# A change to a kernel

A Trainium2 kernel in Tile for eight cores. Each change is traced through the code before it is run; then its result is given, and at the end why.

## The inputs

From the reference program:

~~~python
D_MODEL = 1024
BATCH = 1
SEQ = 512
DEPTH = 2
GRID_W = 64
QBLOCK = 128
NORM_EPS = 1e-6
ROPE_THETA = 10000.0
NEG_INF = -1e30
MLA_HEADS = 8
MLA_Q_RANK = 384
MLA_KV_RANK = 256
MLA_NOPE = 64
MLA_ROPE = 32
MLA_V = 64
DIL_PAIRS = ((128, 1), (512, 4), (2048, 16))
DIL_HALF = 64
DIL_SLOTS = 4
DIL_GROUPS = len(DIL_PAIRS)
DIL_HEADS = DIL_SLOTS * DIL_GROUPS
DIL_HEAD_DIM = 64
GQA_HEADS = 16
GQA_KV_HEADS = 4
GQA_HEAD_DIM = 64
FFN_HIDDEN = -(-8 * D_MODEL // (3 * 256)) * 256
IN_A = MLA_Q_RANK + MLA_KV_RANK + MLA_ROPE
IN_B = 3 * DIL_HEADS * DIL_HEAD_DIM
MIX_IN = IN_A + IN_B
MIX_OUT = MLA_HEADS * MLA_V + DIL_SLOTS * DIL_HEAD_DIM
N_EVEN = (DEPTH + 1) // 2
N_ODD = DEPTH // 2
kernel_name = "hybrid_mla_dilated_axial_gqa_encoder"
_drawn_inputs = setup_float32
def setup_float32(seed: int = 0) -> dict:
    key = jax.random.key(0)
    ks = jax.random.split(key, 18)
    f32 = jnp.float32
    def w(k, shape, fan_in):
        return jax.random.normal(k, shape, f32) * fan_in ** -0.5
    def gain(k, shape):
        return 1.0 + 0.02 * jax.random.normal(k, shape, f32)
    ne, no = N_EVEN, N_ODD
    return {
        "x": jax.random.normal(ks[0], (BATCH, SEQ, D_MODEL), f32),
        "mix_norm_ab": gain(ks[1], (ne, D_MODEL)),
        "w_in_ab": w(ks[2], (ne, D_MODEL, MIX_IN), D_MODEL),
        "mla_q_norm": gain(ks[3], (ne, MLA_Q_RANK)),
        "mla_kv_norm": gain(ks[4], (ne, MLA_KV_RANK)),
        "mla_w_uq": w(ks[5], (ne, MLA_Q_RANK, MLA_HEADS, MLA_NOPE + MLA_ROPE), MLA_Q_RANK),
        "mla_w_ukv": w(ks[6], (ne, MLA_KV_RANK, MLA_HEADS, MLA_NOPE + MLA_V), MLA_KV_RANK),
        "w_out_ab": w(ks[7], (ne, MIX_OUT, D_MODEL), MIX_OUT),
        "mix_norm_c": gain(ks[8], (no, D_MODEL)),
        "gqa_w_q": w(ks[9], (no, D_MODEL, GQA_HEADS * GQA_HEAD_DIM), D_MODEL),
        "gqa_w_kv": w(ks[10], (no, D_MODEL, 2 * GQA_KV_HEADS * GQA_HEAD_DIM), D_MODEL),
        "gqa_q_norm": gain(ks[11], (no, GQA_HEAD_DIM)),
        "gqa_k_norm": gain(ks[12], (no, GQA_HEAD_DIM)),
        "gqa_w_o": w(ks[13], (no, GQA_HEADS * GQA_HEAD_DIM, D_MODEL), GQA_HEADS * GQA_HEAD_DIM),
        "ffn_norm": gain(ks[14], (DEPTH, D_MODEL)),
        "ffn_w_in": w(ks[15], (DEPTH, D_MODEL, 2 * FFN_HIDDEN), D_MODEL),
        "ffn_w_out": w(ks[16], (DEPTH, FFN_HIDDEN, D_MODEL), FFN_HIDDEN),
        "final_norm": gain(ks[17], (D_MODEL,)),
    }
def setup_float32(seed=0):
    import zlib
    import numpy as np
    out = dict(_drawn_inputs(seed))
    spreads = {}
    factors = {'mix_norm_ab': 8.0,
     'mla_q_norm': 8.0,
     'mla_kv_norm': 8.0,
     'mix_norm_c': 8.0,
     'gqa_q_norm': 8.0,
     'gqa_k_norm': 8.0,
     'ffn_norm': 2.682,
     'final_norm': 2.87}
    for name, (base, spread) in spreads.items():
        noise = np.random.default_rng([zlib.crc32(name.encode()), seed]).standard_normal(out[name].shape)
        drawn = base * np.exp(spread * noise) if base else spread * noise
        out[name] = __import__('jax').numpy.asarray(drawn.astype(out[name].dtype))
    for name, factor in factors.items():
        out[name] = (out[name] * factor).astype(out[name].dtype)
    return out
def setup_inputs():
    return {k: jnp.asarray(v).astype(jnp.bfloat16) for k, v in setup_float32(0).items()}
~~~

## The kernel

This version passes the check below. Parts that the changes do not touch are left out, as marked.

~~~python
import numpy as np
import ml_dtypes
from concourse import bass, mybir
A = mybir.ActivationFunctionType
OP = mybir.AluOpType
AX = mybir.AxisListType
BF = mybir.dt.bfloat16
F16 = mybir.dt.float16
F32 = mybir.dt.float32
FR = mybir.dt.float32r
GROUP = [list(range(8))]
EPS = 1e-6
HID = 352
FFN = 2816
def input_shard_spec():
    return {}
def _mask_bias():
    t = np.zeros((8, 128, 2, 1024), np.float32)
    slopes = np.exp2(-8.0 * np.arange(1, 13) / 12)
    a = np.arange(256)
    for c in range(8):
        slot, par = c // 2, c % 2
        own, oth = 2 * a + par, 2 * a + 1 - par
        blocks = []
        for g, dil, keys in ((0, 1, own), (0, 1, oth), (1, 4, own), (2, 16, own)):
            d = np.abs(own[:, None] - keys[None, :])
            ok = (d % dil == 0) & (d // dil <= 64)
            blocks.append(np.where(ok, -slopes[g * 4 + slot] * d, -1e30))
        t[c] = np.concatenate(blocks, 1).reshape(2, 128, 1024).transpose(1, 0, 2)
    return t
def _angles(pos, dim):
    f = 10000.0 ** (-np.arange(0, dim, 2, dtype=np.float32) / np.float32(dim))
    ang = pos.astype(np.float32)[:, None] * f[None, :].astype(np.float32)
    return np.cos(ang).T, np.sin(ang).T
def _rope_local():
    c, s = _angles(np.arange(512), 32)
    t = np.zeros((8, 128, 64), np.float32)
    for core in range(8):
        sl = slice(core * 64, core * 64 + 64)
        t[core, 64:80], t[core, 80:96] = c[:, sl], c[:, sl]
        t[core, 96:112], t[core, 112:128] = -s[:, sl], s[:, sl]
    return t
def _rope_axial():
    tok = np.arange(512)
    cr, sr = _angles(tok // 64, 32)
    cc, sc = _angles(tok % 64, 32)
    cos = np.concatenate([cr, cr, cc, cc], 0)
    sin = np.concatenate([-sr, sr, -sc, sc], 0)
    sin = sin.reshape(2, 2, 16, 512)[:, ::-1].reshape(64, 512)
    return np.stack([np.concatenate([cos, cos], 0), np.concatenate([sin, sin], 0)], 1).astype(np.float32)
def _swap_matrix():
    m = np.zeros((128, 128), np.float32)
    for i in range(128):
        m[i ^ 16, i] = 1.0
    return m
def kernel(tc, ins, outs):
    nc = tc.nc
    V, S, G, T = nc.vector, nc.scalar, nc.gpsimd, nc.tensor
    bdt = ml_dtypes.bfloat16
    c_ident = nc.inline_tensor(np.eye(128, dtype=np.float32).astype(bdt), name="c_ident")
    c_swap = nc.inline_tensor(_swap_matrix().astype(bdt), name="c_swap")
    c_bias = nc.inline_tensor(_mask_bias(), name="c_bias")
    c_rope = nc.inline_tensor(_rope_local(), name="c_rope")
    c_axial = nc.inline_tensor(_rope_axial(), name="c_axial")
    x_d = ins["x"][0]
    def dma(out, in_, eng=None):
        return (eng or nc.sync).dma_start(out=out, in_=in_)
    from contextlib import ExitStack
    ET = mybir.EngineType
    DEP = mybir.DependencyInfo(mybir.DependencyClass.Sync, mybir.DependencyReason.DATA)
    def gate(d, on):
        if on is not None:
            tc.add_manual_dep(d.ins, on.ins.name, DEP, reason="dma pacing")
        return d
    with tc.sbuf_pool(name="cst", bufs=1) as cp, tc.sbuf_pool(name="wts", bufs=1) as wp, tc.sbuf_pool(
        name="act", bufs=1
    ) as ap, tc.sbuf_pool(name="wrk", bufs=2) as kp, tc.psum_pool(name="ps", bufs=1) as pp, ExitStack() as later:
        later.enter_context(tc.manual_schedule(engines={ET.PE, ET.Activation, ET.DVE, ET.SP}))
        l0_stack = ExitStack()
        zp = l0_stack.enter_context(tc.sbuf_pool(name="l0", bufs=1))
        def ps(name="ps", n=512, dt=F32, tag="ps", bufs=8):
            return pp.tile([128, n], dt, name=name, tag=tag, bufs=bufs)
        w_ab = ins["w_in_ab"][0]
        w_a = zp.tile([128, 8, 768], BF, name="w_a")
        def load_wa(i, n):
            dma(w_a[:, i : i + n, 0:672], w_ab[i * 128 : (i + n) * 128, 0:672].rearrange("(k p) n -> p k n", p=128))
        load_wa(0, 2)
        pid = nc.sync.partition_id()
        half = pid // 2
        par = pid % 2
        gn = cp.tile([16, 128], BF, name="gn")
        gn2 = cp.tile([48, 128], BF, name="gn2")
        identb = cp.tile([128, 128], BF, name="identb")
        dma(identb[:], c_ident[:, :], S)
        for r, n, src in (
            (0, 8, ins["mix_norm_ab"][0]),
            (8, 3, ins["mla_q_norm"][0]),
            (11, 2, ins["mla_kv_norm"][0]),
        ):
            dma(gn[r : r + n, :], src.rearrange("(k p) -> k p", p=128), S)
        S.preload_act_table_set("natural_log_exp_and_others")
        xl = zp.tile([64, 1024], BF, name="xl")
        dma(xl[:], x_d[bass.ds(pid * 64, 64), :])
        xt = []
        x4t = zp.tile([128, 4, 1024], BF, name="x4t", tag="xb")
        xv = x_d.rearrange("(a two) d -> two a d", two=2)
        for t in range(4):
            x_t = x4t[:, t, :]
            pr = par if t < 2 else 1 - par
            r0 = (t % 2) * 128
            dma(x_t, xv[bass.ds(pr, 1), r0 : r0 + 128, :].rearrange("o a d -> (o a) d"))
            xt.append(x_t)
        for i in (2, 4, 6):
            load_wa(i, 2)
        w_d = zp.tile([128, 8, 9, 64], BF, name="w_d")
        def load_wd(i):
            which, g = ((0, 0), (0, 1), (0, 2), (1, 1), (1, 2), (1, 0), (2, 0), (2, 1), (2, 2))[i]
            src = w_ab[:, bass.ds(672 + which * 768 + g * 256 + half * 64, 64)]
            dma(w_d[:, :, i, :], src.rearrange("(k p) n -> p k n", p=128))
        rope = cp.tile([128, 64], F32, name="rope")
        w_ukv = zp.tile([128, 2, 8, 128], BF, name="w_ukv")
        w_uq = zp.tile([128, 3, 8, 128], BF, name="w_uq")
        for i in range(4):
            load_wd(i)
        dma(rope[:], c_rope[bass.ds(pid, 1), :, :].rearrange("o p f -> (o p) f"))
        dma(w_ukv[:], ins["mla_w_ukv"][0].rearrange("(k p) h n -> p k h n", p=128))
        for i in range(4, 6):
            load_wd(i)
        for k in range(3):
            dma(w_uq[:, k, :, 0:96], ins["mla_w_uq"][0][k * 128 : k * 128 + 128])
        for i in range(6, 9):
            load_wd(i)
        for r, n, src in (
            (0, 8, ins["mix_norm_c"][0]),
            (8, 8, ins["ffn_norm"][0]),
            (16, 8, ins["ffn_norm"][1]),
            (24, 8, ins["final_norm"][:]),
        ):
            dma(gn2[r : r + n, :], src.rearrange("(k p) -> k p", p=128))
        for r, nm in ((32, "gqa_q_norm"), (33, "gqa_k_norm")):
            for e in range(2):
                dma(gn2[r : r + 1, e * 64 : e * 64 + 64], ins[nm][0].rearrange("(o p) -> o p", o=1))
        w_o = wp.tile([128, 8, 1024], BF, name="w_o", tag="w_o")
        axial = wp.tile([128, 2, 512], F32, name="axial")
        w_q = wp.tile([128, 8, 128], BF, name="w_q")
        w_k = wp.tile([128, 8, 64], BF, name="w_k")
        w_v = wp.tile([128, 8, 64], BF, name="w_v")
        swapm = cp.tile([128, 128], BF, name="swapm")
        def load_late(on):
            gate(dma(swapm[:], c_swap[:, :]), on)
            load_ffn_in(w_fi, 0, (0,))
            dma(axial[:], c_axial[:, :, :])
            dma(w_k[:], ins["gqa_w_kv"][0][:, bass.ds(half * 64, 64)].rearrange("(k p) n -> p k n", p=128))
            dma(w_q[:], ins["gqa_w_q"][0][:, bass.ds(pid * 128, 128)].rearrange("(k p) n -> p k n", p=128))
            dma(w_v[:], ins["gqa_w_kv"][0][:, bass.ds(256 + half * 64, 64)].rearrange("(k p) n -> p k n", p=128))
        def load_ffn_in(w, l, gus=range(2), on=None):
            for gu in gus:
                src = ins["ffn_w_in"][l][:, bass.ds(gu * FFN + pid * HID, HID)]
                gate(dma(w[:, :, gu, :], src.rearrange("(k p) n -> p k n", p=128)), on)
        def load_ffn_out(w, l, rr, on=None):
            r0, r1 = rr[0] * HID, rr[-1] * HID + HID
            src = ins["ffn_w_out"][l][r0:r1, 0:512].rearrange("(r h) n -> h r n", h=HID)
            for j in range(2):
                gate(dma(w[:, rr[0] : rr[-1] + 1, j, :], src[j * 128 : j * 128 + 128]), on if j == 0 else None)
            dma(w[0:96, rr[0] : rr[-1] + 1, 2, :], src[256:352])
        def load_ffn_part(w, l):
            dma(w[:, 0:2, :], ins["ffn_w_out"][l][bass.ds(pid * HID, 256), 512:1024].rearrange("(j p) n -> p j n", p=128))
            dma(w[0:96, 2, :], ins["ffn_w_out"][l][bass.ds(pid * HID + 256, 96), 512:1024])
        w_fi = wp.tile([128, 8, 2, HID], BF, name="w_fi", tag="w_fi")
        identf = cp.tile([128, 128], F32, name="identf")
        ident16 = cp.tile([128, 128], F16, name="ident16")
        onesb = cp.tile([128, 128], BF, name="onesb")
        V.memset(onesb[:], 1.0)
        onesf = cp.tile([128, 128], F32, name="onesf")
        V.memset(onesf[:], 1.0)
        onr = cp.tile([128, 128], FR, name="onr")
        V.tensor_copy(onr[:], onesf[:])
        onmean = cp.tile([128, 128], BF, name="onmean")
        V.memset(onmean[:], 1.0 / 1024)
        blk = cp.tile([128, 128], BF, name="blk")
        V.memset(blk[:], 0.0)
        V.memset(blk[0:64, 0:64], 1.0 / 64)
        V.memset(blk[64:128, 64:128], 1.0 / 64)
        r64 = cp.tile([128, 128], BF, name="r64")
        V.memset(r64[:], 1.0 / 64)
        on64 = cp.tile([64, 128], BF, name="on64")
        V.memset(on64[:], 1.0 / 64)
        eps1 = cp.tile([128, 1], F32, name="eps1")
        V.memset(eps1[:], EPS)
        zrow = cp.tile([1, 512], BF, name="zrow")
# ... lines 191 to 193 left out
        Vd = zp.tile([128, 8, 65], F16, name="Vd")
        V.memset(Vd[:, :, 64:65], 1.0)
        Vm = ap.tile([128, 4, 65], F16, name="Vm")
        G.memset(Vm[:, :, 64:65], 1.0)
        Vg = ap.tile([128, 4, 65], F16, name="Vg")
        G.memset(Vg[:, :, 64:65], 1.0)
        payq = zp.tile([128, 8, 2, 64], F16, name="payq")
        payk = zp.tile([128, 8, 3, 64], F16, name="payk")
        G.memset(payk[96:128, :, 0:2, :], 0.0)
        def keep_busy(n, rhs):
            o = ps("busy")
            for _ in range(n):
                T.matmul(o[:], lhsT=onesb[:], rhs=rhs, start=True, stop=True)
        keep_busy(9, onesb[:, 0:1].broadcast_to([128, 512]))
        gp = ps("gp", 512, BF)
        T.transpose(gp[:, 0:13], gn[0:13, :], identb[0:13, 0:13])
        gains = cp.tile([128, 16], F32, name="gains")
# ... lines 211 to 216 left out
        def rstd(out, in_, scale=1.0, eps=True):
            if eps:
                S.activation(out=out, in_=in_, func=A.Ln, scale=scale, bias=eps1[0 : out.shape[0], :])
            else:
                S.activation(out=out, in_=in_, func=A.Ln, scale=scale)
            return S.activation(out=out, in_=out, func=A.Exp, scale=-0.5)
        def bc(a, n):
            return a.unsqueeze(2).broadcast_to([a.shape[0], a.shape[1], n])
        def bc1(a, n):
            return a.unsqueeze(1).broadcast_to([a.shape[0], n, a.shape[1]])
        def zero_bank(o):
            T.matmul(o, lhsT=zrow[:, 0:128], rhs=zrow[:], start=True, stop=False)
        def scales(t, g0):
            sl = kp.tile([128, 2, 64], F32, name="sl")
            s2 = ap.tile([128, 64], F32, name="s2", tag="s2", bufs=2)
            gs = ap.tile([128, 8, 64], F32, name="gs", tag="gs", bufs=2)
            S.activation(out=sl[:, 0, :], in_=t, func=A.Ln, bias=onesf[:, 0:1])
            S.activation(out=sl[:, 1, :], in_=sl[:, 0, :], func=A.Exp, scale=-0.5)
            S.activation(out=s2[:], in_=sl[:, 0, :], func=A.Exp, scale=-1.0)
            def table():
                V.tensor_tensor(out=gs[:], in0=bc(gains2[:, g0 : g0 + 8], 64), in1=bc1(sl[:, 1, :], 8), op=OP.mult)
            return gs, s2, table
        msl = ap.tile([64, 1], F32, name="msl")
        junk = zp.tile([128, 1024], BF, name="junk", tag="Pd", bufs=2)
# ... lines 241 to 244 left out
        xg = zp.tile([128, 8, 64], F32, name="xg0")
        V.tensor_tensor(out=xg[:], in0=xlp[:].rearrange("p (k t) -> p k t", k=8), in1=bc(gains[:, 0:8], 64), op=OP.mult)
        xlh = zp.tile([128, 8, 64], BF, name="xlh")
        xll = zp.tile([128, 8, 64], BF, name="xll")
        S.copy(xlh[:], xg[:])
        V.tensor_tensor(out=xll[:], in0=xg[:], in1=xlh[:], op=OP.subtract)
        al = ap.tile([64, 1], F32, name="al")
        V.tensor_scalar(out=al[:], in0=msl[:], scalar1=1.0 / 1024, scalar2=EPS, op0=OP.mult, op1=OP.add)
        alhl = ap.tile([64, 2], BF, name="alhl")
        V.tensor_copy(alhl[:, 0:1], al[:])
        V.tensor_tensor(out=alhl[:, 1:2], in0=al[:], in1=alhl[:, 0:1], op=OP.subtract)
        ms = ap.tile([128, 4], F32, name="ms")
        def mean_sq(t):
            S.activation(out=junk[:], in_=xt[t], func=A.Square, accum_out=ms[:, t : t + 1])
        xh = zp.tile([128, 8, 512], BF, name="xh")
        xlo = zp.tile([128, 8, 512], BF, name="xlo")
        def x_transpose(k):
            xp = ps("xp", 512, BF)
            for t in range(4):
                T.transpose(xp[:, t * 128 : t * 128 + 128], xt[t][:, k * 128 : k * 128 + 128], identb[:])
            S.activation(out=xh[:, k, :], in_=xp[:], func=A.Copy, scale=gains[:, k : k + 1])
            V.scalar_tensor_tensor(out=xlo[:, k, :], in0=xp[:], scalar=gains[:, k : k + 1], in1=xh[:, k, :], op0=OP.mult, op1=OP.subtract)
# ... lines 267 to 276 left out
        zsq = zp.tile([128, 5, 64], FR, name="zsq")
        S.activation(out=zsq[:], in_=zv[:, 0:5, :], func=A.Square)
        mean_sq(0)
        zg = zp.tile([128, 5, 64], F32, name="zg")
        V.tensor_tensor(out=zg[:], in0=zv[:, 0:5, :], in1=bc(gains[:, 8:13], 64), op=OP.mult)
        junkv = zp.tile([128, 1024], BF, name="junkv", tag="Pd", bufs=2)
        def mean_sq_v(t):
            V.scalar_tensor_tensor(out=junkv[:], in0=xt[t], scalar=1.0, in1=xt[t], op0=OP.mult, op1=OP.mult, accum_out=ms[:, t : t + 1])
        QA = [zp.tile([128, 256], F16, name=f"QA{g}") for g in range(3)]
        KA = [zp.tile([128, 512 if g == 0 else 256], F16, name=f"KA{g}") for g in range(3)]
        KL = [zp.tile([128, 512 if g == 0 else 256], F16, name=f"KL{g}") for g in range(3)]
        for g in range(3):
            G.memset(KL[g][64:128, :], 0.0)
        def dproj_half(p, c, n, c0, j):
            lw = w_d[:, :, c : c + n, :].rearrange("p k c n -> p k (c n)")
            for k in range(8):
                T.matmul(p[0 : n * 64, 0:256], lhsT=lw[:, k, :], rhs=(xh, xlo)[j][:, k, c0 : c0 + 256], start=(k == 0 and j == 0), stop=(k == 7 and j == 1))
        def dproj_mm(c, n, c0):
            p = ps("dp")
            for j in range(2):
                dproj_half(p, c, n, c0, j)
            return p
        def dproj_out(p, tiles, c0):
            n = len(tiles)
            f = zp.tile([128, 256], F32, name="f", bufs=2)
            V.tensor_tensor(out=f[0 : n * 64, :], in0=p[0 : n * 64, 0:256], in1=rs[0 : n * 64, c0 : c0 + 256], op=OP.mult)
            cs = slice(c0, c0 + 256)
            for i, (w, g) in enumerate(tiles):
                sl = slice(i * 64, i * 64 + 64)
                if w == 0:
                    S.mul(QA[g][0:64, :], f[sl, :], 0.125)
                    V.scalar_tensor_tensor(out=QA[g][64:128, :], in0=f[sl, :], scalar=0.125, in1=QA[g][0:64, :], op0=OP.mult, op1=OP.subtract)
                else:
                    ot = slice(64 - i * 64, 128 - i * 64)
                    S.copy(KA[g][sl, cs], f[sl, :])
                    gate((V if g == 2 else G).tensor_tensor(out=KL[g][0:64, cs], in0=f[sl, :], in1=KA[g][sl, cs], op=OP.subtract), gq if g < 2 else None)
                    if g == 0:
                        S.copy(KA[g][ot, cs], f[sl, :])
                    else:
                        gate(G.tensor_copy(KA[g][ot, cs], KA[g][sl, cs]), gq)
        p1 = ps("dp")
        dproj_half(p1, 0, 2, 0, 0)
        st = ps("st")
        for l in range(2):
            T.matmul(st[:, 0:64], lhsT=alhl[:, l : l + 1].broadcast_to([64, 128]), rhs=identb[0:64, 0:64], start=l == 0, stop=l == 1)
        for i, (m0, m1) in enumerate(((0, 3), (3, 5))):
            o = st[:, 64 + i * 64 : 128 + i * 64]
# ... lines 324 to 327 left out
        rz = ap.tile([128, 3, 64], F32, name="rz")
        se = ap.tile([128, 3, 64], F32, name="se")
# ... lines 330 to 332 left out
        kr = zp.tile([128, 3, 64], F32, name="kr")
        V.tensor_tensor(out=kr[64:128, 0, :], in0=zv[64:128, 5, :], in1=rope[64:128, :], op=OP.mult)
        V.tensor_tensor(out=kr[64:96, 1, :], in0=kr[64:96, 0, :], in1=kr[96:128, 0, :], op=OP.add)
# ... lines 336 to 339 left out
        V.tensor_tensor(out=zg[:, 0:3, :], in0=zg[:, 0:3, :], in1=bc1(rz[:, 1, :], 3), op=OP.mult)
        V.tensor_tensor(out=zg[:, 3:5, :], in0=zg[:, 3:5, :], in1=bc1(rz[:, 2, :], 2), op=OP.mult)
        ch = zp.tile([128, 5, 64], F16, name="ch")
        cl = zp.tile([128, 5, 64], F16, name="cl")
        V.tensor_copy(ch[:], zg[:])
        V.tensor_tensor(out=cl[:], in0=zg[:], in1=ch[:], op=OP.subtract)
        V.tensor_tensor(out=kr[64:96, 2, :], in0=kr[64:96, 1, :], in1=rz[64:96, 0, :], op=OP.mult)
        chd = zp.tile([128, 2, 2, 64], F16, name="chd")
        S.copy(chd[:], ch[:, 3:5, :].unsqueeze(2).broadcast_to([128, 2, 2, 64]))
        krb = bc1(kr[64:96, 2, :], 8)
        S.copy(payk[64:96, :, 0, :], krb)
        mean_sq_v(2)
        V.tensor_tensor(out=payk[64:96, :, 1, :], in0=krb, in1=payk[64:96, :, 0, :], op=OP.subtract)
        SC = float(np.float32(96.0) ** np.float32(-0.5))
        ropes = zp.tile([128, 64], F32, name="ropes")
# ... lines 355 to 359 left out
        kv_ = kps[:].rearrange("p (h t) -> p h t", t=64)
        for h in range(8):
            for k in range(2):
                for j, cc in enumerate((ch, cl)):
                    T.matmul(kv_[0:64, h, :], lhsT=w_ukv[:, k, h, 0:64], rhs=cc[:, 3 + k, :], start=(k == 0 and j == 0), stop=(k == 1 and j == 1))
        vps = ps("vps")
        for k in range(2):
            T.matmul(vps[:], lhsT=chd[:, k].rearrange("p e t -> p (e t)"), rhs=w_ukv[:, k, :, 64:128], start=k == 0, stop=k == 1)
        S.copy(payk[0:64, :, 0, :], kv_[0:64])
        V.tensor_tensor(out=payk[0:64, :, 1, :], in0=kv_[0:64], in1=payk[0:64, :, 0, :], op=OP.subtract)
        S.copy(payk[:, :, 2, :], vps[:].rearrange("p (h d) -> p h d", d=64))
        mean_sq_v(3)
        xres = ap.tile([128, 8, 64], F32, name="xres", tag="xres", bufs=2)
        S.copy(xres[:], xlp[:].rearrange("p (k t) -> p k t", k=8))
        rcol = ap.tile([128, 4], F32, name="rcol")
        rstd(rcol[:], ms[:], scale=1.0 / 1024)
        rhl = ap.tile([128, 2, 4], BF, name="rhl")
        V.tensor_copy(rhl[:, 0, :], rcol[:])
        V.tensor_tensor(out=rhl[:, 1, :], in0=rcol[:], in1=rhl[:, 0, :], op=OP.subtract)
        R5q = zp.tile([128, 2, 8, 64], F16, name="R5q")
        R5k = zp.tile([128, 3, 8, 64], F16, name="R5k")
        R2 = ap.tile([128, 2, 8, 64], F16, name="R2")
        pay2 = ap.tile([128, 8, 64], F16, name="pay2")
        R2m = R2[0:64, 0]
        R2d = R2[64:128, 1, :, 0:32]
        c0_stack = ExitStack()
        cc0 = c0_stack.enter_context(tc.collective(replica_groups=GROUP, shared_outs=[R5q[0:96], R5k[:], R2m, R2d], sems=4))
        def send(cc, i, out, in_, **kw):
            inc = cc.remote_dma_broadcast_einops(out, in_, remote_sem=cc.sems[i], **kw)
            cc.wait_inc(cc.sems[i], inc, acquire=[out])
# ... lines 390 to 397 left out
        for t in range(4):
            for l in range(2):
                T.matmul(rsp[:, t * 128 : t * 128 + 128], lhsT=rhl[:, l, t : t + 1].broadcast_to([128, 128]), rhs=identb[:], start=l == 0, stop=l == 1)
        rs = zp.tile([128, 512], F32, name="rs")
        S.copy(rs[:], rsp[:])
        p3 = dproj_mm(4, 2, 0)
        p4 = dproj_mm(5, 1, 256)
        qr = zp.tile([128, 2, 8, 64], F32, name="qr", tag="sb", bufs=2)
        V.tensor_tensor(out=qr[64:128, 0], in0=qv[64:128], in1=bc1(ropes[64:128, :], 8), op=OP.mult)
        S.mul(payq[0:64, :, 0, :], qv[0:64], SC)
        V.tensor_tensor(out=qr[64:96, 1], in0=qr[64:96, 0], in1=qr[96:128, 0], op=OP.add)
        S.copy(payq[64:96, :, 0, :], qr[64:96, 1])
        V.scalar_tensor_tensor(out=payq[0:64, :, 1, :], in0=qv[0:64], scalar=SC, in1=payq[0:64, :, 0, :], op0=OP.mult, op1=OP.subtract)
        gq = V.tensor_tensor(out=payq[64:96, :, 1, :], in0=qr[64:96, 1], in1=payq[64:96, :, 0, :], op=OP.subtract)
        send(cc0, 0, R5q[0:96], payq[0:96], rearrange="R p S a t -> S p a R t")
        bias = zp.tile([128, 2, 1024], F32, name="bias", tag="xb")
        gate(dma(bias[:], c_bias[bass.ds(pid, 1)].rearrange("o p t n -> (o p) t n")), gq)
        dproj_out(p1, ((0, 0), (0, 1)), 0)
        dproj_out(p2, ((0, 2), (1, 1)), 0)
        dproj_out(p3, ((1, 2), (1, 0)), 0)
        dproj_out(p4, ((1, 0),), 256)
        for t in range(4):
            vp = ps("vp")
            n = 192 if t < 2 else 64
            for k in range(8):
                T.matmul(vp[:, 0:n], lhsT=xh[:, k, t * 128 : t * 128 + 128], rhs=w_d[:, k, 6:9, :].rearrange("p g n -> p (g n)")[:, 0:n], start=k == 0, stop=k == 7)
            S.activation(out=Vd[:, t, 0:64], in_=vp[:, 0:64], func=A.Copy, scale=rcol[:, t : t + 1])
            if t < 2:
                for g in (1, 2):
                    S.activation(out=Vd[:, 2 + 2 * g + t, 0:64], in_=vp[:, g * 64 : g * 64 + 64], func=A.Copy, scale=rcol[:, t : t + 1])
        def scores(terms, nmx, t):
            sp = ps("sp")
            for i, (l, r) in enumerate(terms):
                T.matmul(sp[:], lhsT=l, rhs=r, start=i == 0, stop=i == len(terms) - 1)
            V.tensor_reduce(out=nmx[:, t : t + 1], in_=sp[:], axis=AX.X, op=OP.max, negate=True)
            return sp
        def probs(sp, nmx, P, t):
            return S.activation(out=P[:, t, :], in_=sp[:], func=A.Exp, bias=nmx[:, t : t + 1])
        def transpose_pair(P, PT, i, copy):
            tp = ps("tp", 1024, F16)
            for tt in range(2):
                for kt in range(4):
                    c = (tt * 4 + kt) * 128
                    T.transpose(tp[:, c : c + 128], P[:, i * 2 + tt, kt * 128 : kt * 128 + 128], ident16[:])
            copy(PT[:, i], tp[:].rearrange("p (t k q) -> p t k q", t=2, k=4))
        def pv(lhs, v_of, nt, nk, on):
            op_ = ps("op")
            ov = op_[:, 0 : nt * 65].rearrange("p (t d) -> p t d", d=65)
            for t in range(nt):
                for i in range(nk):
                    T.matmul(ov[:, t, :], lhsT=lhs(t, i), rhs=v_of(i), start=i == 0, stop=i == nk - 1)
            rin = kp.tile([128, 4], F32, name="rin")
            def finish():
                V.reciprocal(out=rin[:, 0:nt], in_=ov[:, :, 64])
                V.tensor_tensor(out=on, in0=ov[:, :, 0:64], in1=bc(rin[:, 0:nt], 64), op=OP.mult)
            return finish
        def m5(b, t=None, n=96):
            v = (R5q[0:n, b] if b < 2 else R5k[0:n, b - 2]).rearrange("p r t -> p (r t)")
            return v if t is None else v[:, t * 128 : t * 128 + 128]
        mxd = ap.tile([128, 2, 2], F32, name="mxd")
        PTd = zp.tile([128, 8, 256], BF, name="PTd")
        def dil_scores(t):
            qs = slice(t * 128, t * 128 + 128)
            P = zp.tile([128, 1024], BF, name="Pd", bufs=2)
            sb = zp.tile([128, 1024], F32, name="sb", tag="sb", bufs=2)
            for b in range(2):
                sp = ps("spd")
                for i, kk in enumerate((KA, KL)):
                    if b == 0:
                        T.matmul(sp[:], lhsT=QA[0][:, qs], rhs=kk[0][:], start=i == 0, stop=i == 1)
                    else:
                        T.matmul(sp[:, 0:256], lhsT=QA[1][:, qs], rhs=kk[1][:], start=i == 0, stop=i == 1)
                if b == 1:
                    for i, kk in enumerate((KA, KL)):
                        T.matmul(sp[:, 256:512], lhsT=QA[2][:, qs], rhs=kk[2][:], start=i == 0, stop=i == 1)
                cs = slice(b * 512, b * 512 + 512)
                V.tensor_tensor_reduce(
                    out=sb[:, cs], in0=sp[:], in1=bias[:, t, cs], scale=-1.0, scalar=3.0e38 if b == 0 else mxd[:, t, 0:1],
                    op0=OP.add, op1=OP.min, accum_out=mxd[:, t, b : b + 1],
                )
            return P, sb
        def dil_exp(t, P, sb):
            S.activation(out=P[:], in_=sb[:], func=A.Exp, scale=-1.0, bias=mxd[:, t, 1:2])
        def dil_transpose(t, P, copy):
            tp = ps("tp", 1024, BF)
            for kt in range(8):
                T.transpose(tp[:, kt * 128 : kt * 128 + 128], P[:, kt * 128 : kt * 128 + 128], identb[:])
            copy(PTd[:, :, t * 128 : t * 128 + 128], tp[:].rearrange("p (k q) -> p k q", q=128))
        nmx = kp.tile([128, 4], F32, name="nmx")
        P = zp.tile([128, 4, 512], F16, name="P")
        PT = zp.tile([128, 2, 2, 4, 128], F16, name="PT")
        sps = [scores([(m5(0, t), m5(2)), (m5(0, t), m5(3)), (m5(1, t), m5(2))], nmx, t) for t in range(4)]
        for t in range(4):
            gp0 = probs(sps[t], nmx, P, t)
            if t == 0:
                load_late(gp0)
        pd = [dil_scores(0)]
        transpose_pair(P, PT, 0, S.copy)
        pd.append(dil_scores(1))
        dil_exp(0, *pd[0])
        gp2 = ps("gp2", 512, BF)
        T.transpose(gp2[:, 0:34], gn2[0:34, :], identb[0:34, 0:34])
        gains2 = cp.tile([128, 40], F32, name="gains2")
        V.tensor_copy(gains2[:, 0:34], gp2[:, 0:34])
        transpose_pair(P, PT, 1, V.tensor_copy)
        dil_exp(1, *pd[1])
        for t in range(2):
            dil_transpose(t, pd[t][0], V.tensor_copy)
        sc0 = scales(se[:, 0, :], 8)
        r5v = R5k[:, 2].rearrange("p (j e) t -> p j e t", e=2)
# ... lines 508 to 510 left out
        onm = kp.tile([128, 4, 64], F16, name="onm")
        fm = pv(lambda t, i: PT[:, t // 2, t % 2, i, :], lambda i: Vm[:, i, :], 4, 4, onm[:])
        fm()
        ond = kp.tile([128, 2, 64], F16, name="ond")
        fd = pv(lambda t, i: PTd[:, i, t * 128 : t * 128 + 128], lambda i: Vd[:, i, :], 2, 8, ond[:])
        fd()
        otm = ps("otm", 512, F16)
        for t in range(4):
            T.transpose(otm[0:64, t * 128 : t * 128 + 128], onm[:, t, :], ident16[:])
        V.tensor_copy(pay2[0:64], otm[0:64, :].rearrange("p (s i) -> p s i", i=64))
        send(cc0, 2, R2m, pay2[0:64], rearrange="R p S f -> S p R f")
        otd = ps("otd", 512, F16)
        for t in range(2):
            T.transpose(otd[0:64, t * 128 : t * 128 + 128], ond[:, t, :], ident16[:])
        payd = ap.tile([128, 8, 32], F16, name="payd")
        gm = V.tensor_copy(payd[64:128], otd[0:64, 0:256].rearrange("p (s i) -> p s i", i=32))
        send(cc0, 1, R2d, payd[64:128], rearrange="R p S f -> S p R f")
        sc0[2]()
        c0_stack.close()
        w_fo = wp.tile([128, 8, 3, 512], BF, name="w_fo", tag="w_fo")
        load_ffn_in(w_fi, 0, (1,), on=gq)
        dma(w_o[64:128, 0:4, :], ins["w_out_ab"][0][512:768, :].rearrange("(s p) n -> p s n", p=64))
        dma(w_o[0:64, :, :], ins["w_out_ab"][0][0:512, :].rearrange("(r p) n -> p r n", p=64))
        load_ffn_out(w_fo, 0, range(0, 2))
        load_ffn_out(w_fo, 0, range(2, 4), on=gm)
        def halves(hf):
            return slice(hf * 4, hf * 4 + 4)
        def stage_out(x_old, quarters, sc=None, cc=None, xa=None):
            x = ap.tile([128, 8, 64], F32, name="xres", tag="xres", bufs=2)
            sq = kp.tile([128, 8, 64], BF, name="sq")
            for q in range(4):
                ks = slice(q * 2, q * 2 + 2)
                ov = quarters(q)
                V.tensor_tensor(out=x[:, ks], in0=ov, in1=x_old[:, ks], op=OP.add)
                if cc:
                    xo = ap.tile([128, 2, 64], F16, name="xo", tag=f"xo{q}")
                    V.tensor_tensor(out=xo[:], in0=x[:, ks], in1=sc[0][:, ks], op=OP.mult)
                    send(cc, q, xa[q][:], xo[:], repeat="R p k t -> S p k R t")
                if q % 2:
                    S.activation(out=sq[:, halves(q // 2)], in_=x[:, halves(q // 2)], func=A.Square)
            return x, sq
        def quarter_bank(name):
            return ps(name)[:, 0:128].rearrange("p (m t) -> p m t", t=64)
        def attn_out(lhs, rhs, first=None):
            def quarter(q):
                o = quarter_bank("oproj")
                for m in (q * 2, q * 2 + 1):
                    for r in range(8):
                        i = T.matmul(o[:, m % 2, :], lhsT=lhs(r, m), rhs=rhs(r), start=r == 0, stop=r == 7)
                        if first and m == 0 and r == 0:
                            first(i)
                return o
            return quarter
        def mean_square(sq):
            mp = ps("mp")
            for k in range(8):
                T.matmul(mp[:, 0:64], lhsT=onmean[:], rhs=sq[:, k, :], start=k == 0, stop=k == 7)
            return mp
        def ratio2(mp, s2):
            q2 = kp.tile([128, 64], F32, name="q2")
            V.scalar_tensor_tensor(out=q2[:], in0=mp[:, 0:64], scalar=EPS, in1=s2[:], op0=OP.add, op1=OP.mult)
            return q2
        def columns(xa):
            return [xa[k // 2][:, k % 2].rearrange("p r t -> p (r t)") for k in range(8)]
        ovd = [ps(f"oprojd{i}")[:, 0:256].rearrange("p (m t) -> p m t", t=64) for i in range(2)]
        for m in range(8):
            for s in range(4):
                T.matmul(
                    ovd[m // 4][:, m % 4, :].rearrange("p (i e) -> p e i", e=2), lhsT=w_o[64:128, s, m * 128 : m * 128 + 128],
                    rhs=R2[64:128, 1, 2 * s : 2 * s + 2, 0:32], start=s == 0, stop=s == 3,
                )
        xd = ap.tile([128, 8, 64], F32, name="xres", tag="xres", bufs=2)
        for hf in range(2):
            V.tensor_tensor(out=xd[:, halves(hf)], in0=ovd[hf], in1=xres[:, halves(hf)], op=OP.add)
        l0_stack.close()
        l1p = later.enter_context(tc.sbuf_pool(name="l1", bufs=1, reuse_waits="tile"))
        def xhalves():
            return [l1p.tile([128, 2, 8, 64], F16, name="xall", tag=f"xall{q}", bufs=2) for q in range(4)]
        def open_ffn():
            xa = xhalves()
            hp = [l1p.tile([128, 8, 64], F16, name="hp", tag=f"hp{j}") for j in range(3)]
            rc = [l1p.tile([128, 8, 64], F16, name="rc", tag=f"rc{j}") for j in range(3)]
            ra = l1p.tile([128, 8, 64], F32, name="ra", tag="ra")
            stack = ExitStack()
            cc = stack.enter_context(
                tc.collective(replica_groups=GROUP, shared_outs=[t[:] for t in xa] + [rc[j][0 : NJ[j]] for j in range(3)] + [ra[:]], sems=8)
            )
            return stack, cc, xa, hp, rc, ra
        NJ = (128, 128, 96)
        def ffn(opened, sq, s2, g_next, w_fi, w_fo, w_fp, mid, extra=None):
            stack, cc, xa, hp, rc, ra = opened
            xk = columns(xa)
            sc = None
            rall = ra[:].rearrange("p r t -> p (r t)")
            for j in range(3):
# ... lines 606 to 610 left out
                for c, (p, gu, k) in enumerate(order):
                    i = T.matmul(p[0:n, :], lhsT=w_fi[:, k, gu, j * 128 : j * 128 + n], rhs=xk[k], start=k == 0, stop=k == 7)
                    if j == 0 and c == 3:
                        mp = mean_square(sq)
                        q2 = ratio2(mp, s2)
                        rl = kp.tile([128, 64], F32, name="rl")
                        i = rstd(rl[:], q2[:], eps=False)
                        send(cc, 7, ra[:], rl[:], repeat="R p t -> S p R t")
                        if g_next is not None:
                            sc = scales(mp[:, 0:64], g_next)
                        S.preload_act_table_set("silu_and_others")
                        mid(i)
                g1 = l1p.tile([128, 512], F32, name="g1", bufs=2)
                V.tensor_tensor(out=g1[0:n, :], in0=pg[0:n, :], in1=rall[0:n], op=OP.mult)
                sg = l1p.tile([128, 512], F32, name="sg", bufs=2)
# ... lines 626 to 635 left out
            def out(cc, base, rb):
                pb = [l1p.tile([128, 8, 2, 64], F16, name="pb", tag=f"pb{i}") for i in range(2)]
# ... lines 638 to 650 left out
                def terms(j, q):
                    n = NJ[j]
                    for m in (q * 2, q * 2 + 1):
                        for r in range(8):
                            T.matmul(oq[q][:, m % 2, :], lhsT=w_fo[0:n, r, j, m * 128 : m * 128 + 128], rhs=rc[j][0:n, r, :], start=False, stop=(j == 2 and m % 2 == 1 and r == 7))
                for o in oq:
                    T.matmul(o, lhsT=zrow[:, 0:128], rhs=zrow[:, 0:128], start=True, stop=False)
# ... lines 658 to 660 left out
                def quarter(q):
                    if q < 2:
                        terms(2, q)
                        return oq[q]
                    o = quarter_bank("osum")
                    for r in range(8):
                        T.matmul(o, lhsT=ident16[:], rhs=rb[q - 2][:, r, :], start=r == 0, stop=r == 7)
                    return o
                return quarter
            return sc, out
        opened = open_ffn()
        tq = l1p.tile([128, 2, 512], F32, name="tq")
        tk = l1p.tile([64, 2, 512], F32, name="tk")
        sw16 = cp.tile([128, 128], F16, name="sw16")
        ii = cp.tile([64, 2, 2, 64], F16, name="ii")
        kA = l1p.tile([128, 512], F16, name="kA")
        qA = l1p.tile([128, 512], F16, name="qA")
        def prep1():
            V.tensor_scalar(out=tk[:], in0=axial[0:64], scalar1=gains2[0:64, 33:34], scalar2=None, op0=OP.mult)
            V.tensor_scalar(out=tq[:], in0=axial[:], scalar1=gains2[:, 32:33], scalar2=0.125, op0=OP.mult, op1=OP.mult)
            G.tensor_copy(sw16[:], swapm[:])
            for e in range(2):
                G.tensor_copy(ii[:, 0, e, :], identb[0:64, 0:64])
                G.tensor_copy(ii[:, 1, e, :], swapm[0:64, 0:64])
        x1, sq1 = stage_out(
            xd, attn_out(lambda r, m: w_o[0:64, r, m * 128 : m * 128 + 128], lambda r: R2[0:64, 0, r, :]), sc0, opened[1], opened[2]
        )
        prep1()
        keep_busy(3, w_fi[:, 0].rearrange("p g n -> p (g n)")[:, 0:512])
        w_o1 = wp.tile([128, 8, 1024], BF, name="w_o1", tag="w_o")
        w_fp = l1p.tile([128, 3, 512], BF, name="w_fp", tag="w_fp", bufs=2)
        def load_o1(i, on=None):
            gate(dma(w_o1[:, i * 4 : i * 4 + 4], ins["gqa_w_o"][0][i * 512 : i * 512 + 512].rearrange("(r p) n -> p r n", p=128)), on)
        def mid0(i):
            load_ffn_out(w_fo, 0, range(4, 6), on=i)
            load_ffn_out(w_fo, 0, range(6, 8))
            load_ffn_part(w_fp, 0)
            load_o1(0)
        sc1, out0 = ffn(opened, sq1, sc0[1], 0, w_fi, w_fo, w_fp, mid0)
        R3 = ap.tile([128, 8, 64], F16, name="R3")
        pay3 = ap.tile([128, 8, 64], F16, name="pay3")
        xa = xhalves()
        qa = l1p.tile([128, 8, 64], BF, name="qa")
        rb = [l1p.tile([128, 8, 128], F16, name="rb", tag=f"rb{i}") for i in range(2)]
        c1_stack = ExitStack()
        cc1 = c1_stack.enter_context(tc.collective(replica_groups=GROUP, shared_outs=[t[:] for t in xa + rb] + [R3[:], qa[:]], sems=8))
        x2, sq2 = stage_out(x1, out0(cc1, 6, rb), sc1, cc1, xa)
        xk = columns(xa)
        keep_busy(2, w_o1[:, 0, 0:512])
        kp_, qp = ps("kp1"), ps("qp1")
        def k_mm(ks):
            for k in ks:
                i = T.matmul(kp_[0:64, :], lhsT=w_k[:, k, :], rhs=xk[k], start=k == 0, stop=k == 7)
            return i
        def q_mm(ks):
            for k in ks:
                T.matmul(qp[:], lhsT=w_q[:, k, :], rhs=xk[k], start=k == 0, stop=k == 7)
        k_mm((0, 1))
        q_mm((0, 1))
        mp2 = mean_square(sq2)
        q2_ = ratio2(mp2, sc1[1])
        qhl = kp.tile([128, 64], BF, name="qhl")
        V.tensor_scalar(out=qhl[0:64, :], in0=q2_[0:64, :], scalar1=EPS, scalar2=None, op0=OP.mult)
        g1 = V.scalar_tensor_tensor(out=qhl[64:128, :], in0=q2_[64:128, :], scalar=EPS, in1=qhl[0:64, :], op0=OP.mult, op1=OP.subtract)
        send(cc1, 5, qa[:], qhl[:], repeat="R p t -> S p R t")
        sc2 = scales(mp2[:, 0:64], 16)
        k_mm((2, 3))
        q_mm((2,))
        k_mm((4, 5))
        k_mm((6, 7))
        q_mm((3, 4, 5))
        eq = qa[:].rearrange("p r t -> p (r t)")
        w_fi1 = wp.tile([128, 8, 2, HID], BF, name="w_fi", tag="w_fi")
        load_ffn_in(w_fi1, 1, on=g1)
        load_o1(1)
        w_fo1 = wp.tile([128, 8, 3, 512], BF, name="w_fo", tag="w_fo")
        w_fp1 = l1p.tile([128, 3, 512], BF, name="w_fp", tag="w_fp", bufs=2)
        load_ffn_out(w_fo1, 1, range(0, 2))
        vp = ps("vp1")
        def values(ts):
            for t in ts:
                for k in range(8):
                    T.matmul(vp[:, t * 64 : t * 64 + 64], lhsT=xk[k][:, t * 128 : t * 128 + 128], rhs=w_v[:, k, :], start=k == 0, stop=k == 7)
        def square(p, n):
            sq = l1p.tile([128, 512], BF, name="sq1", bufs=2)
            S.activation(out=sq[0:n, :], in_=p[0:n, :], func=A.Square)
            return sq
        def stat_mm(sq, n, on):
            mp = ps("mp1")
            T.matmul(mp[:], lhsT=on, rhs=sq[0:n, :], start=True, stop=False)
            T.matmul(mp[:], lhsT=r64[:], rhs=eq, start=False, stop=True)
            return mp
        def stat(mp, half):
            r = l1p.tile([128, 512], F32, name="r1", bufs=2)
            S.activation(out=r[:], in_=mp[:], func=A.Ln)
            half()
            S.activation(out=r[:], in_=r[:], func=A.Exp, scale=-0.5)
            return r
        def tables(p, n, tab):
            ab = l1p.tile([128, 2, 512], F16, name="ab", bufs=2)
            V.tensor_tensor(out=ab[0:n], in0=bc1(p[0:n, :], 2), in1=tab[:], op=OP.mult)
            return ab
        def rotate(ab, n, ia, ib):
            rp = ps("rp")
            T.matmul(rp[:], lhsT=ia, rhs=ab[0:n, 0, :], start=True, stop=False)
            T.matmul(rp[:], lhsT=ib, rhs=ab[0:n, 1, :], start=False, stop=True)
            return rp
        sqk = square(kp_, 64)
        abk = tables(kp_, 64, tk)
        mpk = stat_mm(sqk, 64, on64[:])
        q_mm((6, 7))
        sqq = []
        rk = stat(mpk, lambda: sqq.append(square(qp, 128)))
        krp = rotate(abk, 64, ii[:, 0].rearrange("p e n -> p (e n)"), ii[:, 1].rearrange("p e n -> p (e n)"))
        abq = tables(qp, 128, tq)
        rq = stat(stat_mm(sqq[0], 128, blk[:]), lambda: None)
        values((0, 1, 2))
        vq = ps("vq")
        for t in range(4):
            T.matmul(vq[:, t : t + 1], lhsT=eq[:, t * 128 : t * 128 + 128], rhs=r64[:, 0:1], start=True, stop=True)
        rcv = kp.tile([128, 4], F32, name="rcv")
        S.activation(out=rcv[:], in_=vq[:, 0:4], func=A.Ln, scale=1.0 / EPS)
        S.activation(out=rcv[:], in_=rcv[:], func=A.Exp, scale=-0.5)
        V.tensor_tensor(out=kA[0:64, :], in0=krp[0:64, :], in1=rk[0:64, :], op=OP.mult)
        qrp = rotate(abq, 128, ident16[:], sw16[:])
        values((3,))
        V.tensor_tensor(out=qA[:], in0=qrp[:], in1=rq[:], op=OP.mult)
# ... lines 788 to 790 left out
        on2 = kp.tile([128, 4, 2, 64], F16, name="on2")
        nmx1 = [kp.tile([128, 4], F32, name="nmx") for _ in range(2)]
        P1 = [l1p.tile([128, 4, 512], F16, name="P", tag=f"P{h}") for h in range(2)]
        PT1 = [l1p.tile([128, 2, 2, 4, 128], F16, name="PT", tag=f"PT{h}") for h in range(2)]
        sp1 = [[None] * 4 for _ in range(2)]
        def sc(h, t):
            sl = slice(h * 64, h * 64 + 64)
            sp1[h][t] = scores([(qA[sl, t * 128 : t * 128 + 128], kA[sl, :])], nmx1[h], t)
        def pr(h, t):
            probs(sp1[h][t], nmx1[h], P1[h], t)
        def pv1(h):
            return pv(lambda t, i: PT1[h][:, t // 2, t % 2, i, :], lambda i: Vg[:, i, :], 4, 4, on2[:, :, h, :])
# ... lines 803 to 823 left out
        for t in range(4):
            T.transpose(ot3[:, t * 128 : t * 128 + 128], on2[:, t].rearrange("p e d -> p (e d)"), ident16[:])
        keep_busy(4, w_o1[:, 0, 0:512])
        V.tensor_copy(pay3[:], ot3[:].rearrange("p (s i) -> p s i", i=64))
        send(cc1, 4, R3[:], pay3[:], rearrange="R p S f -> S p R f")
        c1_stack.close()
        opened = open_ffn()
        x3, sq3 = stage_out(
            x2, attn_out(lambda r, m: w_o1[:, r, m * 128 : m * 128 + 128], lambda r: R3[:, r, :]), sc2, opened[1], opened[2]
        )
        keep_busy(2, w_o1[:, 0, 0:512])
        def mid1(i):
            load_ffn_out(w_fo1, 1, range(2, 4), on=i)
            load_ffn_part(w_fp1, 1)
            load_ffn_out(w_fo1, 1, range(4, 6))
            load_ffn_out(w_fo1, 1, range(6, 8))
        _, out1 = ffn(opened, sq3, sc2[1], None, w_fi1, w_fo1, w_fp1, mid1)
        yall = [l1p.tile([64, 8, 256], BF, name=f"yall{q}") for q in range(4)]
        rb = [l1p.tile([128, 8, 128], F16, name="rb", tag=f"rb{i}") for i in range(2)]
        f_stack = ExitStack()
        cc = f_stack.enter_context(tc.collective(replica_groups=GROUP, shared_outs=[t[:] for t in yall + rb], sems=6))
        x4, sq = stage_out(x3, out1(cc, 4, rb))
        yt = l1p.tile([64, 4, 256], BF, name="yt")
        xg_ = kp.tile([128, 8, 64], F32, name="xg_")
        mp = ps("mp")
        for hf in range(2):
            V.tensor_tensor(out=xg_[:, halves(hf)], in0=x4[:, halves(hf)], in1=bc(gains2[:, 24 + hf * 4 : 28 + hf * 4], 64), op=OP.mult)
        for k in range(8):
            T.matmul(mp[0:64, 0:1], lhsT=sq[:, k, :], rhs=onmean[:, 0:1], start=k == 0, stop=k == 7)
        rf = kp.tile([64, 1], F32, name="rf")
        rstd(rf[:], mp[0:64, 0:1])
        ov_ = outs[0][0].rearrange("(r p) (q f) -> q p r f", p=64, q=4)
        for q in range(4):
# ... lines 857 to 861 left out
            else:
                V.tensor_scalar(out=yt[:, q, :], in0=yp[0:64, 0:256], scalar1=rf[:], scalar2=None, op0=OP.mult)
            send(cc, q, yall[q][:], yt[:, q, :], repeat="R p f -> S p R f")
        f_stack.close()
# ... lines 866 to 868 left out
~~~

## The check

Each version is built for the chip and then run in the instruction-level simulator with its race detector on. The run must end, and the outputs must be finite and agree with the reference within bounds. A version can fail by a data race, a semaphore race, a deadlock, NaN or inf, wrong values, a read of memory that it has not written, or a refusal by the build. The simulator fills memory that was never written with NaN and refuses most reads of bytes that still belong to an earlier tile. Tile gives a tile its slot at its first write; tiles of one tag take their slots in the order in which the code first writes them, while other ready work may be reordered; a deadlock over slots is found when the kernel is built.

## Change 1, to the kernel above

~~~diff
--- before.py
+++ after.py
@@ -75,7 +75,7 @@
     with tc.sbuf_pool(name="cst", bufs=1) as cp, tc.sbuf_pool(name="wts", bufs=1) as wp, tc.sbuf_pool(
         name="act", bufs=1
     ) as ap, tc.sbuf_pool(name="wrk", bufs=2) as kp, tc.psum_pool(name="ps", bufs=1) as pp, ExitStack() as later:
-        later.enter_context(tc.manual_schedule(engines={ET.PE, ET.Activation, ET.DVE, ET.SP}))
+        later.enter_context(tc.manual_schedule(engines={ET.PE, ET.Activation, ET.DVE, ET.SP, ET.Pool}))
         l0_stack = ExitStack()
         zp = l0_stack.enter_context(tc.sbuf_pool(name="l0", bufs=1))
         def ps(name="ps", n=512, dt=F32, tag="ps", bufs=8):
@@ -141,15 +141,12 @@
             for e in range(2):
                 dma(gn2[r : r + 1, e * 64 : e * 64 + 64], ins[nm][0].rearrange("(o p) -> o p", o=1))
         w_o = wp.tile([128, 8, 1024], BF, name="w_o", tag="w_o")
-        axial = wp.tile([128, 2, 512], F32, name="axial")
+        axial = wp.tile([64, 2, 512], F32, name="axial")
         w_q = wp.tile([128, 8, 128], BF, name="w_q")
         w_k = wp.tile([128, 8, 64], BF, name="w_k")
         w_v = wp.tile([128, 8, 64], BF, name="w_v")
         swapm = cp.tile([128, 128], BF, name="swapm")
-        def load_late(on):
-            gate(dma(swapm[:], c_swap[:, :]), on)
-            load_ffn_in(w_fi, 0, (0,))
-            dma(axial[:], c_axial[:, :, :])
+        def load_kvq():
             dma(w_k[:], ins["gqa_w_kv"][0][:, bass.ds(half * 64, 64)].rearrange("(k p) n -> p k n", p=128))
             dma(w_q[:], ins["gqa_w_q"][0][:, bass.ds(pid * 128, 128)].rearrange("(k p) n -> p k n", p=128))
             dma(w_v[:], ins["gqa_w_kv"][0][:, bass.ds(256 + half * 64, 64)].rearrange("(k p) n -> p k n", p=128))
@@ -167,6 +164,7 @@
             dma(w[:, 0:2, :], ins["ffn_w_out"][l][bass.ds(pid * HID, 256), 512:1024].rearrange("(j p) n -> p j n", p=128))
             dma(w[0:96, 2, :], ins["ffn_w_out"][l][bass.ds(pid * HID + 256, 96), 512:1024])
         w_fi = wp.tile([128, 8, 2, HID], BF, name="w_fi", tag="w_fi")
+        bias = zp.tile([128, 2, 1024], F32, name="bias", tag="xb")
         identf = cp.tile([128, 128], F32, name="identf")
         ident16 = cp.tile([128, 128], F16, name="ident16")
         onesb = cp.tile([128, 128], BF, name="onesb")
@@ -371,6 +369,9 @@
         mean_sq_v(3)
         xres = ap.tile([128, 8, 64], F32, name="xres", tag="xres", bufs=2)
         S.copy(xres[:], xlp[:].rearrange("p (k t) -> p k t", k=8))
+        dma(bias[:], c_bias[bass.ds(pid, 1)].rearrange("o p t n -> (o p) t n"))
+        dma(swapm[:], c_swap[:, :])
+        load_ffn_in(w_fi, 0, (0,))
         rcol = ap.tile([128, 4], F32, name="rcol")
         rstd(rcol[:], ms[:], scale=1.0 / 1024)
         rhl = ap.tile([128, 2, 4], BF, name="rhl")
@@ -410,8 +411,12 @@
         V.scalar_tensor_tensor(out=payq[0:64, :, 1, :], in0=qv[0:64], scalar=SC, in1=payq[0:64, :, 0, :], op0=OP.mult, op1=OP.subtract)
         gq = V.tensor_tensor(out=payq[64:96, :, 1, :], in0=qr[64:96, 1], in1=payq[64:96, :, 0, :], op=OP.subtract)
         send(cc0, 0, R5q[0:96], payq[0:96], rearrange="R p S a t -> S p a R t")
-        bias = zp.tile([128, 2, 1024], F32, name="bias", tag="xb")
-        gate(dma(bias[:], c_bias[bass.ds(pid, 1)].rearrange("o p t n -> (o p) t n")), gq)
+        w_fo = wp.tile([128, 8, 3, 512], BF, name="w_fo", tag="w_fo")
+        load_ffn_in(w_fi, 0, (1,), on=gq)
+        dma(w_o[64:128, 0:4, :], ins["w_out_ab"][0][512:768, :].rearrange("(s p) n -> p s n", p=64))
+        dma(w_o[0:64, :, :], ins["w_out_ab"][0][0:512, :].rearrange("(r p) n -> p r n", p=64))
+        load_ffn_out(w_fo, 0, range(0, 2))
+        dma(axial[:], c_axial[0:64, :, :])
         dproj_out(p1, ((0, 0), (0, 1)), 0)
         dproj_out(p2, ((0, 2), (1, 1)), 0)
         dproj_out(p3, ((1, 2), (1, 0)), 0)
@@ -489,8 +494,6 @@
         sps = [scores([(m5(0, t), m5(2)), (m5(0, t), m5(3)), (m5(1, t), m5(2))], nmx, t) for t in range(4)]
         for t in range(4):
             gp0 = probs(sps[t], nmx, P, t)
-            if t == 0:
-                load_late(gp0)
         pd = [dil_scores(0)]
         transpose_pair(P, PT, 0, S.copy)
         pd.append(dil_scores(1))
@@ -527,11 +530,6 @@
         send(cc0, 1, R2d, payd[64:128], rearrange="R p S f -> S p R f")
         sc0[2]()
         c0_stack.close()
-        w_fo = wp.tile([128, 8, 3, 512], BF, name="w_fo", tag="w_fo")
-        load_ffn_in(w_fi, 0, (1,), on=gq)
-        dma(w_o[64:128, 0:4, :], ins["w_out_ab"][0][512:768, :].rearrange("(s p) n -> p s n", p=64))
-        dma(w_o[0:64, :, :], ins["w_out_ab"][0][0:512, :].rearrange("(r p) n -> p r n", p=64))
-        load_ffn_out(w_fo, 0, range(0, 2))
         load_ffn_out(w_fo, 0, range(2, 4), on=gm)
         def halves(hf):
             return slice(hf * 4, hf * 4 + 4)
@@ -676,8 +674,9 @@
         kA = l1p.tile([128, 512], F16, name="kA")
         qA = l1p.tile([128, 512], F16, name="qA")
         def prep1():
-            V.tensor_scalar(out=tk[:], in0=axial[0:64], scalar1=gains2[0:64, 33:34], scalar2=None, op0=OP.mult)
-            V.tensor_scalar(out=tq[:], in0=axial[:], scalar1=gains2[:, 32:33], scalar2=0.125, op0=OP.mult, op1=OP.mult)
+            V.tensor_scalar(out=tk[:], in0=axial[:], scalar1=gains2[0:64, 33:34], scalar2=None, op0=OP.mult)
+            for e in range(2):
+                V.tensor_scalar(out=tq[e * 64 : e * 64 + 64], in0=axial[:], scalar1=gains2[0:64, 32:33], scalar2=0.125, op0=OP.mult, op1=OP.mult)
             G.tensor_copy(sw16[:], swapm[:])
             for e in range(2):
                 G.tensor_copy(ii[:, 0, e, :], identb[0:64, 0:64])
@@ -695,7 +694,7 @@
             load_ffn_out(w_fo, 0, range(4, 6), on=i)
             load_ffn_out(w_fo, 0, range(6, 8))
             load_ffn_part(w_fp, 0)
-            load_o1(0)
+            load_kvq()
         sc1, out0 = ffn(opened, sq1, sc0[1], 0, w_fi, w_fo, w_fp, mid0)
         R3 = ap.tile([128, 8, 64], F16, name="R3")
         pay3 = ap.tile([128, 8, 64], F16, name="pay3")
@@ -732,6 +731,7 @@
         eq = qa[:].rearrange("p r t -> p (r t)")
         w_fi1 = wp.tile([128, 8, 2, HID], BF, name="w_fi", tag="w_fi")
         load_ffn_in(w_fi1, 1, on=g1)
+        load_o1(0)
         load_o1(1)
         w_fo1 = wp.tile([128, 8, 3, 512], BF, name="w_fo", tag="w_fo")
         w_fp1 = l1p.tile([128, 3, 512], BF, name="w_fp", tag="w_fp", bufs=2)
~~~

### Trace

1. Hunks in order.
 - `manual_schedule` gains `ET.Pool`.
 - `axial` goes from [128, 2, 512] to [64, 2, 512] F32. `load_late` becomes `load_kvq`, holding only the w_k, w_q and w_v DMAs.
 - `bias` (zp, tag `xb`) is declared earlier.
 - The DMAs of `bias`, `swapm` and half 0 of `w_fi` move to just after `S.copy(xres...)`, without gates.
 - `w_fo`, half 1 of `w_fi`, both parts of `w_o`, `load_ffn_out(w_fo, 0, range(0, 2))` and the `axial` DMA move to just after send 0.
 - The `load_late(gp0)` call is removed, and the old block after `c0_stack.close()` is removed.
 - `prep1` builds `tq` in two 64-partition halves.
 - In `mid0`, `load_o1(0)` is replaced by `load_kvq()`.
 - `load_o1(0)` reappears after `load_ffn_in(w_fi1, 1, on=g1)`.

2. Pool in program order. Can an in-order Pool queue wait on something that comes behind it? The printed Pool compute is the memsets of Vm, Vg, payk and KL, then the gated KL subtractions and KA copies of `dproj_out`, then `sw16` and `ii` in `prep1`. The gated ones wait on `gq`, a VectorE instruction written earlier, and on the ScalarE copy of `f` in `KA` (the subtractions on `f` itself too), with `f` written by VectorE from `p` and `rs`, all also earlier. With `f` at bufs=2, the third `f` waits for the Pool reads of the first, and those reads depend on `gq` and the first `f` only. Every edge points backwards in the text, so no cycle appears in this printed compute.

3. `bias` in slot `xb`. `x4t` holds 4 × 1024 × 2 = 8192 bytes per partition; `bias` holds 2 × 1024 × 4 = 8192. The tag has one slot. Does a read of `x4t` remain after the first write of `bias`? `xt` is read by `x_transpose`, `mean_sq` and `mean_sq_v`. The last printed one is `mean_sq_v(3)`, two statements before `dma(bias[:], ...)`. The later value matmuls read `xh`, not `xt`. The DMA is after the readers and waits on the slot's release, and `dil_scores` reads `bias` under the same name. The `mean_sq(1)` call lies in left-out lines, position not shown. The early `tile()` call takes no slot, since the slot comes at the first write. This closes on the release.

4. `w_fi`, `w_fo`, `w_o`, first versions. These are the first tiles of their tags, so no earlier tile holds their slots. `w_fi[:, :, 0, :]` is written after xres and `[:, :, 1, :]` after send 0; their first printed reader is `keep_busy(3, w_fi[:, 0]...)`, after both. `w_o[64:128, 0:4]` feeds `ovd`, and `w_o[0:64]` feeds `attn_out`; both come after `c0_stack.close()`. `w_fo` slots 0 to 1 are loaded early, 2 to 3 remain gated on `gm`, and 4 to 7 come in `mid0`. The gate `gq` exists before the moved `load_ffn_in(w_fi, 0, (1,), on=gq)`. Closed.

5. `axial` and `tq`. The table `_rope_axial` concatenates `[cos, cos]` and `[sin, sin]`, so rows 64 to 127 repeat rows 0 to 63, and `c_axial[0:64]` suffices. The gain `gains2[0:64, 32:33]` replaces `gains2[:, 32:33]`: row 32 of `gn2` is filled by `for e in range(2)` with the same 64 values twice, so the second half equals the first. For e = 1 the input starts at partition 0 and the output at 64; both inputs, tensor and pointer scalar, start in quadrant 0. The Trainium skill's VectorE page makes an output quadrant different from the previous one hold an instruction, and its hang concerns two tensor inputs in different quadrants; there is one tensor input here. Both halves of `tq` are written. Closed.

6. w_k, w_q, w_v. They are now written in `mid0`, called in `ffn` at j == 0, c == 3. The first readers are `k_mm((0, 1))` and `q_mm((0, 1))`, after `ffn` and `stage_out` of x2. `half` and `pid` are unchanged. Closed.

7. `w_o1`, first half. Before, `mid0` wrote `w_o1[:, 0:4]` via `load_o1(0)`. Who reads those bytes first? After `x2, sq2 = stage_out(x1, out0(cc1, 6, rb), sc1, cc1, xa)` comes
 `keep_busy(2, w_o1[:, 0, 0:512])`,
 two matmuls with `rhs` equal to row r = 0 of `w_o1`, columns 0 to 511. In the new text both writers, `load_o1(0)` and `load_o1(1)`, stand after `load_ffn_in(w_fi1, 1, on=g1)`. That is after the `k_mm` calls, the first three `q_mm` calls, `mean_square(sq2)`, the send of `qa` and `scales`. Does any other line write `w_o1` earlier? `load_o1` is its only printed writer, and its two calls are these.

8. Could another tile's bytes make the read valid? `w_o1` has tag `w_o` in `wp`, bufs=1, so it is to take the slot of `w_o`. The slot is taken at the first write, and that write is behind the read in the text. At the `keep_busy` there is no written `w_o1` at all; the physical bytes at best hold `w_o`, an earlier tile. Dependency tracking follows earlier writers, so a later DMA would only be ordered after the matmuls, never before them. TensorE is in manual order, so the matmuls stay ahead. The result of `busy` is discarded, so values do not matter, but the read itself is of bytes never written under that tile.

9. Remaining readers of `w_o1`: `keep_busy(4, ...)` before `pay3`, `attn_out` for x3 and `keep_busy(2, ...)` after it. All stand after both `load_o1` calls. The w_fi1 load keeps its gate `g1`, and `w_fo1` and `w_fp1` are unchanged. In per-partition bytes, `axial` stays at 4096, so no space grows in the printed lines.

10. Weighing. Steps 2 to 6 and 9 close. Steps 7 and 8 do not: on every schedule `keep_busy(2, w_o1[:, 0, 0:512])` reads a tile with no earlier write. The forecast is a read of memory never written, or still belonging to `w_o`, met at that first `keep_busy` after x2. A builder that stops at a tile without a slot would be a second form of the same fault.

Verdict before the run: it reads memory that it has not written, or goes out of bounds (chance of passing: 4 in 100).

### Result

The version read memory that it had not written, or went out of bounds.

~~~text
concourse.bass_interp.WorkerFailure: Worker process crashed during simulation: 1 (exit code 1), 2 (exit code 1), 3 (exit code 1), 4 (exit code 1), 5 (exit code 1), 6 (exit code 1), 8 (exit code 1)
Worker 1 raised RuntimeError: Attempt to read data for sbuf tensor w_o1_1068 (id: 126) accessed memory that's potentially conflicting with
- w_o_162 (line 143, id: 16)
(The other workers' errors are in this exception's `raised`, and on stderr.)
~~~

## Trying a fix

Steps 7 and 8 found this fault: `w_o1_1068` (id 126) is the tile read by the first `keep_busy`, and `w_o_162` (line 143, id 16) is the earlier tile. The repair needs a written, still-live operand there; `w_fi` supplies it without moving `load_o1(0)` back.

~~~diff
--- before.py
+++ after.py
@@ -706,5 +706,5 @@
         x2, sq2 = stage_out(x1, out0(cc1, 6, rb), sc1, cc1, xa)
         xk = columns(xa)
-        keep_busy(2, w_o1[:, 0, 0:512])
+        keep_busy(2, w_fi[:, 0].rearrange("p g n -> p (g n)")[:, 0:512])
         kp_, qp = ps("kp1"), ps("qp1")
         def k_mm(ks):
~~~

`w_fi` is fully written before `ffn` reads it, and `w_fi1` is first written only after this `keep_busy`, so the read is legal and the later load waits for it. The slice takes 512 of 704 columns in the same dtype, as an earlier call does. No space or count changes. The remaining risk is a fault hidden behind this one, most likely in the Pool order with left-out lines or in the reuse of `xb`. Chance of passing: 84 in 100.

The patched version passed the check.

The run confirms, in the simulator and not on a chip, that the other edits pass together once `keep_busy` reads `w_fi`; none was tested alone. The patch cures the fault and keeps the later load of `w_o1`. It adds a reader for the `w_fi1` load to wait for, but adds no order that the load did not already have: it is gated on `g1`, which needs `mean_square(sq2)`, issued on TensorE behind these matmuls.

## Why change 1 failed

The deciding rule is the stated check: most reads of bytes that still belong to an earlier tile are refused, and this matmul's read is one of them. Before the change, `load_o1(0)` in `mid0` stood ahead of this `keep_busy` and wrote `w_o1[:, 0:4]`, so row 0 had a writer to wait for.

On a chip (not run) the matmuls would multiply stale weights into a bank named `busy` that nothing printed reads, so the numbers would not suffer. Since the read does not wait for the load and the load can be ordered behind it, only the checker objects.

The trace in hindsight. The forecast was right, by the right cause. Steps 7 and 8 decided it. The recounted figures hold: `x4t` and `bias` 8192 bytes each, rows 64 to 127 of the axial table repeating rows 0 to 63.

Step 9 holds on space: in the kernel above `w_fo` was already a tile of `wp`, which is open around layer 0's pool, so its 8 × 3 × 512 × 2 = 24576 bytes were needed beside layer 0's pool before the change too.

Step 2 is false in a detail: the first `f`, from `dproj_out(p1, ((0, 0), (0, 1)), 0)`, feeds only `QA` through ScalarE and VectorE, so the third `f` waits for no Pool read. The fourth `f` is the first to wait for one, the `KL[1]` subtraction on the second `f`, which also reads `KA[1]`; these edges still point backwards, so its conclusion stands.

Step 3 also miscounts: two statements stand between `mean_sq_v(3)` and `dma(bias[:], ...)`, so the call is three statements before the DMA. Nothing rests on that.

Step 3 rested partly on the unseen `mean_sq(1)`, and step 2 on unseen Pool lines; the patched version, which keeps both edits and passes, settles those doubts for this check.

To carry over. When a weight load moves later, list every reader of that tile, including warm-up matmuls whose result is discarded, and check that each still follows a write of the bytes it reads, above all where the tile reuses an earlier tile's slot.
